# A change to a kernel

A Trainium2 kernel in raw Bass. Each change is traced through the code before it is run; then its result is given, and at the end why.

## The inputs

From the reference program:

~~~python
D_MODEL = 2048
BATCH = 1
SEQ = 256
DEPTH = 1
HEAD_DIM = 128
N_ATT_HEADS = 8
N_KV_GROUPS = 2
HEADS_PER_GROUP = N_ATT_HEADS // N_KV_GROUPS
ATT_WIDTH = N_ATT_HEADS * HEAD_DIM
KV_WIDTH = N_KV_GROUPS * HEAD_DIM
N_CONV_GROUPS = 8
CONV_WIDTH = N_CONV_GROUPS * HEAD_DIM
MIX_WIDTH = ATT_WIDTH + CONV_WIDTH
N_MIX_GROUPS = N_ATT_HEADS + N_CONV_GROUPS
N_BRANCH = 3
CMP_BLOCK = 32
CMP_STRIDE = 16
CMP_HIDDEN = 512
SLC_BLOCK = 64
N_SELECT = 16
WINDOW = 512
Q_BLOCK = 128
CONV_K = 3
PEER_HEADS = 8
N_KEYS = 128
N_EXPERTS = N_KEYS * N_KEYS
PEER_QDIM = 256
PEER_HALF = PEER_QDIM // 2
PEER_TOPK = 16
TOKEN_CHUNK = 128
ALPHA = (2.0 * DEPTH) ** 0.25
BETA = (8.0 * DEPTH) ** -0.25
LN_EPS = 1e-5
RMS_EPS = 1e-6
NEG_INF = -1e30
FORCE_BONUS = 1e4
SPLIT_SIZES = (ATT_WIDTH, KV_WIDTH, KV_WIDTH, KV_WIDTH, KV_WIDTH, KV_WIDTH, KV_WIDTH,
               N_ATT_HEADS * N_BRANCH, CONV_WIDTH, CONV_WIDTH, CONV_WIDTH)
IN_WIDTH = sum(SPLIT_SIZES)
def setup_inputs(seed: int = 0) -> dict:
    key = jax.random.key(seed)
    ks = jax.random.split(key, 24)
    L, D = DEPTH, D_MODEL
    nrm = lambda k, shape, sc: jax.random.normal(k, shape, jnp.float32) * sc
    col_scale = np.concatenate([
        np.ones(ATT_WIDTH), np.ones(KV_WIDTH), np.full(KV_WIDTH, BETA), np.ones(KV_WIDTH),
        np.full(KV_WIDTH, BETA), np.ones(KV_WIDTH), np.full(KV_WIDTH, BETA),
        np.ones(N_ATT_HEADS * N_BRANCH), np.full(CONV_WIDTH, BETA), np.ones(CONV_WIDTH),
        np.ones(CONV_WIDTH)]).astype(np.float32)
    return {
        'x': nrm(ks[0], (BATCH, SEQ, D), 1.0),
        'w_in': nrm(ks[1], (L, D, IN_WIDTH), D ** -0.5) * jnp.asarray(col_scale),
        'cmp_k_pos': nrm(ks[2], (L, CMP_BLOCK, HEAD_DIM), 0.1),
        'cmp_k_w1': nrm(ks[3], (L, CMP_BLOCK * HEAD_DIM, CMP_HIDDEN), (CMP_BLOCK * HEAD_DIM) ** -0.5),
        'cmp_k_b1': nrm(ks[4], (L, CMP_HIDDEN), 0.01),
        'cmp_k_w2': nrm(ks[5], (L, CMP_HIDDEN, HEAD_DIM), CMP_HIDDEN ** -0.5),
        'cmp_v_pos': nrm(ks[6], (L, CMP_BLOCK, HEAD_DIM), 0.1),
        'cmp_v_w1': nrm(ks[7], (L, CMP_BLOCK * HEAD_DIM, CMP_HIDDEN), (CMP_BLOCK * HEAD_DIM) ** -0.5),
        'cmp_v_b1': nrm(ks[8], (L, CMP_HIDDEN), 0.01),
        'cmp_v_w2': nrm(ks[9], (L, CMP_HIDDEN, HEAD_DIM), CMP_HIDDEN ** -0.5),
        'conv_w': nrm(ks[10], (L, CONV_K, CONV_WIDTH), 0.5),
        'head_norm_g': 1.0 + nrm(ks[11], (L, MIX_WIDTH), 0.02),
        'w_out': nrm(ks[12], (L, MIX_WIDTH, D), BETA * MIX_WIDTH ** -0.5),
        'ln1_g': 1.0 + nrm(ks[13], (L, D), 0.02),
        'ln1_b': nrm(ks[14], (L, D), 0.01),
        'w_query': nrm(ks[15], (L, D, PEER_HEADS * PEER_QDIM), D ** -0.5),
        'sub_keys': nrm(ks[16], (L, PEER_HEADS, 2, N_KEYS, PEER_HALF), PEER_HALF ** -0.5),
        'expert_u': nrm(ks[17], (L, N_EXPERTS, D), D ** -0.5),
        'expert_v': nrm(ks[18], (L, N_EXPERTS, D), BETA),
        'ln2_g': 1.0 + nrm(ks[19], (L, D), 0.02),
        'ln2_b': nrm(ks[20], (L, D), 0.01),
    }
def setup_inputs(seed=0):
    import zlib
    import numpy as np
    out = dict(_drawn_inputs(seed))
    spreads = {}
    factors = {'cmp_k_pos': 3.051, 'cmp_k_b1': 31.207, 'cmp_v_b1': 2.96, 'ln2_g': 8.508, 'ln2_b': 16.746}
    for name, (base, spread) in spreads.items():
        noise = np.random.default_rng([zlib.crc32(name.encode()), seed]).standard_normal(out[name].shape)
        drawn = base * np.exp(spread * noise) if base else spread * noise
        out[name] = __import__('jax').numpy.asarray(drawn.astype(out[name].dtype))
    for name, factor in factors.items():
        out[name] = (out[name] * factor).astype(out[name].dtype)
    return out
~~~

## The kernel

This version passes the check below. Parts that the changes do not touch are left out, as marked.

~~~python
import concourse.bass as bass
from concourse import mybir
F32 = mybir.dt.float32
# ... lines 4 to 9 stand in the diff
P = 128
D = 2048
SEQ = 256
KC = D // P
# ... lines 14 to 21 left out
B0 = U0 + CONV_W
C0 = B0 + CONV_W
NCMP = (SEQ - 32) // 16 + 1
CHID = 512
# ... lines 26 to 33 stand in the diff
V0_PICKS = TOPK * PH
PE_PICKS = V0_PICKS + TOPK
# ... lines 36 to 52 stand in the diff
JOBS = [(0, (0,)), (1, (0,)), (0, (1,)), (1, (1,))] + [(h, (0, 1)) for h in range(2, PH)]
QBANK = (4, 2)
SBANK = (7, 6)
ALPHA = 2.0 ** 0.25
# ... lines 57 to 72 left out
ORDER = item_table()
# ... lines 74 to 79 left out
def O(j, i):
    return ITEM["O", j, i]
# ... lines 82 to 95 left out
def build(nc, x, w_in, cmp_k_pos, cmp_k_w1, cmp_k_b1, cmp_k_w2, cmp_v_pos, cmp_v_w1, cmp_v_b1, cmp_v_w2,
# ... lines 97 to 106 left out
    def at(name, shape, dt, offset=None):
        n = 2 if dt is BF16 else 4
        for s in shape[1:]:
            n *= s
        if offset is None:
            offset, top[0] = top[0], top[0] + (n + 31) // 32 * 32
        assert offset + n <= nc.sbuf_usable_end, name
        return nc.alloc_sbuf_tensor_at(name, shape, dt, offset=offset)
    K = 1024
    o_act = top[0]
# ... lines 117 to 122 left out
    o_ring = top[0]
    w_ring = at("w_ring", [P, 4, 8, 256], F32, o_ring)
    oc = o_ring + 16 * K
    top[0] = oc + 128 * K
    xh = at("xh", [P, 2, D], F32, oc + 16 * K)
# ... lines 128 to 179 left out
    w2 = at("w2", [P, 2, 4, HD], F32, oc + 58 * K)
    gw_hl = at("gw_hl", [P, KC, 64], F32R, oc + 48 * K)
    gw = at("gw", [P, KC, 24], F32, oc + 52 * K)
    g_raw = at("g_raw", [56, SEQ], F32, oc + 54 * K)
    hT = at("hT", [P, KC, HTW], F32, o_act)
    mixr = at("mixr", [P, KC, P], F32, o_act + 16 * K + 512)
# ... lines 186 to 194 stand in the diff
        for s in shape[1:]:
            n *= s
        t = at(name, shape, dt, rpos[0])
        rpos[0] += (n + 31) // 32 * 32
        assert rpos[0] <= oc + 112 * K, name
# ... lines 200 to 211 left out
    o_lo = top[0]
    w_lo = at("w_lo", [P, RING, 512], F32R)
    eid = at("eid", [P, NU, TOPK], U32, o_lo)
    b_val = at("b_val", [P, NU, TOPK], F32, o_lo + 1 * K)
    b_id = at("b_id", [P, 2, NU, TOPK], F32, o_lo + 2 * K)
    u_dot = at("u_dot", [P, NU, TOPK], F32, o_lo + 4 * K)
    gate = at("gate", [P, NU, TOPK], F32, o_lo + 5 * K)
    n_max = at("n_max", [P, NU], F32, o_lo + 6 * K)
    g_sum = at("g_sum", [P, NU], F32, o_lo + 6 * K + 64)
    g_inv = at("g_inv", [P, NU], F32, o_lo + 6 * K + 128)
    l2st = at("l2st", [P, 2, 4, 6], F32, o_lo + 6 * K + 192)
    l2mv = at("l2mv", [P, 2, 2], F32, o_lo + 6 * K + 384)
    l2rs = at("l2rs", [P, 2], F32, o_lo + 6 * K + 416)
    l2nb = at("l2nb", [P, 1], F32, o_lo + 6 * K + 480)
    eps2 = at("eps2", [P, 1], F32, o_lo + 6 * K + 448)
    qp = at("qp", [P, 2, 2, HTW], F32, o_lo + 6 * K + 512)
# ... lines 228 to 245 stand in the diff
    ident = at("ident", [P, P], F32)
    ident_a = at("ident_a", [P, P], F32)
    iota_key = at("iota_key", [P, NKEY], F32)
    iota_row = at("iota_row", [P, FD], F32)
    iota16 = iota_key[:, 0:16]
# ... lines 251 to 259 left out
    bank = [psum_all[:, i, :] for i in range(8)]
    names = """s_ident s_const s_small s_cw2 s_skeys s_lnrow s_ln2row s_out
        tr_done tr_hi tr_lo params_T params_ok s_gw gw_hi_ok gw_ready gate_mm graw_ok gateT_mm gsum_ok gate_sig gates_ok
        blk_raw blk_hi_ok blk_ready hid_mm hraw_ok hsum_mm hid_ready hidT_mm hidT_ok cmp_mm cmp_ok
        hi_done lo_done slot_used acc_act acc_dve
        qk_done biased exps probs_ready pt_done pt_act pt_dve o_done y_att
        squared y_conv norm_mm rms_ok mixf_ready mix_hi_ok mix_ready
# ... lines 267 to 273 stand in the diff
    s_wh = [nc.alloc_semaphore(f"s_wh{i}") for i in range(4)]
    s_w1 = [nc.alloc_semaphore(f"s_w1_{i}") for i in range(5)]
# ... lines 276 to 281 stand in the diff
        n = 1
        for s in shape:
            n *= s
        names_ = "abc"[:len(shape)]
        if len(shape) == 1:
            return bank[i][:, 0:n]
        return bank[i][:, 0:n].rearrange("p (%s) -> p %s" % (" ".join(names_), " ".join(names_)),
                                         **dict(zip(names_, shape)))
    def raw_item(n):
        key = ORDER[n]
# ... lines 292 to 298 left out
        before = [m for m in range(n) if JOBS[m][0] % 2 == JOBS[n][0] % 2]
        return before[-1] + 1 if before else 0
    def gb_count(n):
        return sum(1 for h, ts in JOBS[:n + 1] if 0 in ts)
    def query_done(n):
        h, ts = JOBS[n]
# ... lines 305 to 310 left out
    def _(sp):
        def load_x(q):
            sp.dma_start(xh[:, :, 512 * q:512 * q + 512], x_v[:, :, 512 * q:512 * q + 512]).then_inc(s_x[q], 16)
        def load_tile(n):
# ... lines 315 to 317 left out
            if n >= 4:
                sp.wait_ge(S["lo_done"], chunk_end(n - 4))
# ... lines 320 to 335 left out
        def load_wq(j, q):
            for n in range(2):
                sp.dma_start(wq_ring[j % 2][:, q, 2 * n:2 * n + 2, :],
                             wq_v[:, 4 * q + 2 * n:4 * q + 2 * n + 2, 512 * j:512 * j + 512]
                             ).then_inc((s_wa, s_wb)[j % 2][q], 16)
        for j in range(4):
            for r in range(4):
                sp.wait_ge(S["lo_done"], chunk_end(2 * TILES + 4 * j + r - 4))
                k = KORD[j][4 * r]
                for m in range(2):
                    sp.dma_start(wo_ring[:, r, 2 * m:2 * m + 2, :],
                                 wout_v[:, k + 2 * m:k + 2 * m + 2, 512 * j:512 * j + 512]).then_inc(s_w[r], 16)
                if j == 2:
                    sp.wait_ge(S["sk_mm"], 4)
# ... lines 350 to 372 stand in the diff
                         ).then_inc(S["s_ln2row"], 16)
        sp.wait_ge(S["final_ok"], 1)
        last = TOPK * NU - 1
        sp.wait_ge(s_v[last % RV], 16 * (last // RV + 1))
        sp.dma_start(out_v[:, 0, :], y0[:, :]).then_inc(S["s_out"], 16)
        for q in range(4):
            sp.wait_ge(S["final_ok"], q + 2)
            sp.dma_start(out_v[:, 1, 512 * q:512 * q + 512], xh[:, 1, 512 * q:512 * q + 512]).then_inc(S["s_out"], 16)
        sp.wait_ge(S["s_out"], 16 * 5)
    @block.gpsimd
    def _(pool):
# ... lines 384 to 397 left out
        for dst, src in small:
            pool.dma_start(dst, src).then_inc(S["s_small"], 16)
# ... lines 400 to 448 left out
        pool.wait_ge(S["slot_used"], done(21))
        pool.dma_start(skeys[:, :, :], sub_keys[0].rearrange("h c n d -> n (h c) d")).then_inc(S["s_skeys"], 16)
        def gather_u(n, k):
            m = TOPK * n + k
            if k == 0:
# ... lines 454 to 466 stand in the diff
                pool.wait_ge(S["wq_used"], 12)
            if m == EARLY_V:
                pool.wait_ge(S["wq_used"], 16)
            if RV <= m < PE_PICKS + RV:
                pool.wait_ge(S["v_used"], m - RV + 1)
            if m >= PE_PICKS + RV:
                pool.wait_ge(S["v_dve"], m - RV - PE_PICKS + 1)
# ... lines 474 to 485 stand in the diff
                for k in range(EARLY_V):
                    gather_v(0, k)
        sent = TOPK * AHEAD
        for m in range(EARLY_V, TOPK * NU):
            while sent < min(TOPK * NU, TOPK * AHEAD + (m + 1) * 5 // 4):
# ... lines 491 to 498 left out
    def _(pe):
        def t_slot(t, c):
# ... lines 501 to 519 left out
            ins.then_inc(S["slot_used"], 1)
# ... lines 521 to 531 left out
        def c_slot(q):
# ... lines 533 to 540 left out
            nc.tensor.matmul(acc[0:30, :], blk_hl[:, kv, j, 0:30], w_lo[:, n % RING, :], start=False, stop=False,
                             skip_group_check=True).then_inc(S["slot_used"], 1)
# ... lines 543 to 647 left out
        def query_mm(n, c, k):
            h, ts = JOBS[n]
            j = h // 2
            cols = slice(0 if 0 in ts else P + 2, SEQ + 2 if 1 in ts else P + 2)
# ... lines 652 to 661 left out
        def scores_of(n):
            h, ts = JOBS[n]
# ... lines 664 to 670 left out
            if same_bank_before(n):
                pe.wait_ge(S["score_ok"], same_bank_before(n))
# ... lines 673 to 678 left out
            pe.wait_ge(S["stT_ok"], 2 if 1 in ts else 1)
# ... lines 680 to 688 left out
        units = (4, 4, 6, 6, 8, 8, 8, 8)
# ... lines 690 to 698 left out
        nc.tensor.transpose(bank[2][:, 104:136], lnrow[0:32, :], ident[0:32, 0:32]).then_inc(S["params_T"], 1)
# ... lines 700 to 790 left out
        def transpose_stats(t, b):
            pe.wait_ge(S["std_ok"], t + 1)
            pe.wait_ge(S["mean_ok"], t + 1)
            nc.tensor.transpose(bank[b][0:2, 0:P], st2[:, t, :], ident[:, :]).then_inc(S["st_mm"], 1)
# ... lines 795 to 812 left out
        for n in range(2, len(JOBS)):
            pe.wait_ge(S["qp_ok"], same_bank_before(n))
            pe.wait_ge(S["gb_ok"], gb_count(same_bank_before(n) - 1))
            for c in range(2):
                for k in range(KC):
                    query_mm(n, c, k)
                if c == 0 and n > 2:
# ... lines 820 to 846 stand in the diff
            if t and f < FD - RD:
                ins.then_inc(S["dense_used"], 1)
        def sums_back(t):
            src = (sum0, sum1)[t]
# ... lines 851 to 862 stand in the diff
                                           ident_a[:, :], start=False, stop=True, skip_group_check=True)
                ins.then_inc(S["t0_part"], 1)
                pe.wait_ge(S["dense_ok"], NG_T)
# ... lines 866 to 873 stand in the diff
                                       v_slot[m % RV][:, P * c:P * c + P], ident[:, :], is_transpose=True,
                                       start=(m in (0, V0_PICKS) and c % 4 == 0), stop=False, skip_group_check=True)
            ins.then_inc(S["v_used"], 1)
        for b in range(TOPK - 5, NG_T):
            dense_rows(1, b)
        pe.wait_ge(S["dense_ok"], 2 * NG_T)
        pe.wait_ge(S["part_ok"], 2)
        for f in range(FD):
# ... lines 882 to 884 left out
            pe.wait_ge(s_d[f % RD], 16 * (f // RD + 1))
# ... lines 886 to 888 left out
        for m in range(SPLIT, TOPK * NU):
            if m == SPLIT + 6:
                pe.wait_ge(S["v_dve"], SPLIT - PE_PICKS)
                for q in range(2):
                    nc.tensor.matmul(bank[q][:, :], ident[:, :], xh[:, 1, 512 * q:512 * q + 512], start=False, stop=False)
            pe.wait_ge(s_v[m % RV], 16 * (m // RV + 1))
            for q in range(2):
                ins = nc.tensor.matmul(bank[q][:, :], diag[:, m % TOPK, :], v_slot[m % RV][:, 512 * q:512 * q + 512],
                                       start=False, stop=(m == TOPK * NU - 1))
                if m == TOPK * NU - 1:
                    ins.then_inc(S["t1_left"], 1)
            if m < TOPK * NU - 1:
                ins.then_inc(S["v_left"], 1)
    @block.scalar
    def _(act):
        at_item = [0]
        def hi_to(end):
            while at_item[0] < end:
                n = at_item[0]
                key = ORDER[n]
                if key[0] == "C":
                    if key[1] % 2 == 0:
                        act.wait_ge(s_w1[key[1] // 2 % 5], 16 * (key[1] // 10 + 1))
# ... lines 912 to 917 left out
                if n >= RING:
                    act.wait_ge(S["slot_used"], n - RING + 1)
                nc.scalar.activation(w_hi[:, n % RING, :], raw_item(n), ACT.Copy).then_inc(S["hi_done"], 1)
# ... lines 921 to 925 left out
        def tile_out(t, dst, src, scale=1.0):
            act.wait_ge(S["slot_used"], done(t))
            nc.scalar.activation(dst, src, ACT.Copy, scale=scale).then_inc(S["acc_act"], 1)
# ... lines 929 to 941 left out
        def block_hi(kv):
            act.wait_ge(S["blk_raw"], kv + 1)
            nc.scalar.activation(blk_hl[:, kv, :, 0:30], blk[:, :, :], ACT.Copy).then_inc(S["blk_hi_ok"], 1)
        def hidden_raw(kv):
            act.wait_ge(S["hid_mm"], kv + 1)
            nc.scalar.activation(hraw[0:62, kv, :], bank[(2, 4)[kv]][0:62, :], ACT.Copy).then_inc(S["hraw_ok"], 1)
# ... lines 948 to 951 left out
        def expo(g, r, part):
# ... lines 953 to 961 left out
            if part == 2:
                for t in range(2):
                    ins = nc.scalar.activation(scc[:, t, 0:NCMP], scc[:, t, 0:NCMP], ACT.Exp,
                                               bias=nmx[:, 4 + t:5 + t], accum_out=sums[:, 4 + t:5 + t])
# ... lines 966 to 970 left out
        def att_out(g, r):
# ... lines 972 to 974 left out
            nc.scalar.activation(y_sb[:, r, :], bank[6][:, 0:SEQ], ACT.Copy).then_inc(S["y_att"], 1)
# ... lines 976 to 991 left out
        def mix_att(g):
            act.wait_ge(S["mixf_ready"], (1, 2)[g])
            nc.scalar.activation(mix_hi[:, R * g:R * g + R, :], y_sb[:, 0:4, :], ACT.Copy).then_inc(S["mix_hi_ok"], 1)
# ... lines 995 to 1006 left out
        nc.scalar.activation(gw_hl[:, :, 0:24], gw[:, :, :], ACT.Copy).then_inc(S["gw_hi_ok"], 1)
        hi_to(20)
        block_hi(1)
        for t in range(2, TILES):
            for c in range(8):
# ... lines 1012 to 1014 left out
                if (t, c) == (3, 7):
                    act.wait_ge(S["gate_mm"], 1)
                    nc.scalar.activation(g_raw[0:56, :], bank[3][0:56, 0:SEQ], ACT.Copy).then_inc(S["graw_ok"], 1)
# ... lines 1018 to 1095 left out
        for n in range(4):
            hi_to(O(1, 4 + n))
            act.wait_ge(S["sk_mm"], n + 1)
            nc.scalar.activation(skT[:, 4 * n:4 * n + 4, :].rearrange("p a n -> p (a n)"), bank[2 + n][:, :],
                                 ACT.Copy).then_inc(S["sk_ok"], 1)
# ... lines 1101 to 1103 left out
        def row_out(t, k0, k1, b, ready):
            act.wait_ge(S["yt_mm"], ready)
            for k in range(k0, k1):
                ins = nc.scalar.activation(hT[:, k, TCOL[t]], bank[b][:, 128 * (k - k0):128 * (k - k0) + 128], ACT.Copy,
                                           scale=lncol[:, k:k + 1])
            ins.then_inc(S["hT_act"], 1)
        def root_of(t):
            act.wait_ge(S["var_ok"], t + 1)
            nc.scalar.activation(st2[:, t, 1:2], lnmv[:, t, 1:2], ACT.Sqrt, bias=eps[:, 1:2]).then_inc(S["std_ok"], 1)
        def stats_out(t, b):
            act.wait_ge(S["st_mm"], t + 1)
            nc.scalar.activation(stT[0:2, t, :], bank[b][0:2, 0:P], ACT.Copy).then_inc(S["stT_ok"], 1)
        def query_out(n):
            h, ts = JOBS[n]
            b = h % 2
            cols = slice(0 if 0 in ts else P + 2, SEQ + 2 if 1 in ts else P + 2)
# ... lines 1120 to 1123 left out
        def gb_out(n):
            b = JOBS[n][0] % 2
            act.wait_ge(S["gb_mm"], gb_count(n))
            nc.scalar.activation(gb[0:2, b, :].rearrange("p (c n) -> p c n", c=2),
                                 psum_all[0:2, QBANK[b]:QBANK[b] + 2, 384:512], ACT.Copy).then_inc(S["gb_ok"], 1)
# ... lines 1129 to 1137 stand in the diff
        root_of(0)
        query_out(0)
        stats_out(0, 6)
        gb_out(0)
        score_out(0)
        def expo_gate(n):
            act.wait_ge(S["ids_ok"], n + 2)
            nc.scalar.activation(b_val[:, n, :], b_val[:, n, :], ACT.Exp, bias=n_max[:, n:n + 1],
                                 scale=lnrs[:, n // PH:n // PH + 1], accum_out=g_sum[:, n:n + 1]).then_inc(S["exp_ok"], 1)
        def gelu_unit(n):
            act.wait_ge(S["dots_done"], TOPK * (n + 1))
            nc.scalar.activation(u_dot[:, n, :], u_dot[:, n, :], ACT.Gelu_apprx_tanh).then_inc(S["gelu_ok"], 1)
        def scaled(m):
            n, k = divmod(m, TOPK)
            if k == 0:
                act.wait_ge(S["coef_ok"], n + 1)
            act.wait_ge(s_v[m % RV], 16 * (m // RV + 1))
            nc.scalar.activation(v_slot[m % RV][:, :], v_slot[m % RV][:, :], ACT.Copy, scale=gate[:, n, k:k + 1]
                                 ).then_inc(S["v_scaled"], 1)
        def sums_out(t):
            act.wait_ge(*((S["t0_part"], 1), (S["v_used"], PE_PICKS))[t])
            for q in range(4):
                ins = nc.scalar.activation((sum0, sum1)[t][:, 4 * q:4 * q + 4, :].rearrange("p c t -> p (c t)"),
                                           bank[(4, 0)[t] + q][:, :], ACT.Copy)
            ins.then_inc(S["part_ok"], 1)
# ... lines 1163 to 1173 left out
        for n in range(2, len(JOBS)):
            query_out(n)
            if 0 in JOBS[n][1]:
                gb_out(n)
            score_out(n)
            if n in (5, 7, 8):
                expo_gate((5, 7, 8).index(n))
# ... lines 1181 to 1248 stand in the diff
            ins = nc.scalar.activation(diag[:, k, :], ident[:, :], ACT.Copy, scale=gate[:, NU - 1, k:k + 1])
        ins.then_inc(S["diag_ok"], 1)
        for t in range(2):
            root(t)
    @block.vector
    def _(dve):
        V = nc.vector
# ... lines 1256 to 1267 left out
        def blocks(kv):
            dve.wait_ge(S["slot_used"], done(kv))
            for g in range(NG):
                for hh in range(2):
                    src = bank[kv][:, 256 * g + 16 * hh:256 * g + 16 * hh + 240].rearrange("p (n s) -> p s n", s=16)
# ... lines 1273 to 1281 left out
        def bias(g, r):
# ... lines 1283 to 1296 left out
            V.tensor_scalar(nmx[:, :], mx[:, :], -1.0, None, ALU.mult).then_inc(S["biased"], 1)
        def scale(g, r):
# ... lines 1299 to 1314 left out
        def conv_in(t):
            dve.wait_ge(S["slot_used"], done(t))
# ... lines 1317 to 1329 left out
        def conv_out(t):
            pair = (t - 2) % 10 // 9
            dve.wait_ge(S["slot_used"], done(t))
# ... lines 1333 to 1350 left out
        def out_rows(j):
            acc = (6, 0)[j % 2]
            dve.wait_ge(S["slot_used"], O(j, KC - 1) + 1)
            for b in range(2):
                cols = xh[:, b, 512 * j:512 * j + 512]
# ... lines 1356 to 1379 left out
        for t in range(2, TILES):
            for c in range(8):
                lo_to(T(t, c))
                first = 2 if t < 10 else 5
# ... lines 1384 to 1481 left out
        def last_row(t):
            cols = xh[:, t, 1536:2048]
            V.scalar_tensor_tensor(cols, cols, ALPHA, bank[t][:, :], ALU.mult, ALU.add).then_inc(S["row3_ok"], 1)
            dve.drain()
            V.bn_stats(lnst[:, t, 3, :], cols)
        def mean_of(t):
# ... lines 1488 to 1490 left out
            V.tensor_scalar(st2[:, t, 0:1], lnmv[:, t, 0:1], -1.0, None, ALU.mult).then_inc(S["mean_ok"], 1)
# ... lines 1492 to 1501 left out
        dve.wait_ge(S["slot_used"], N_ITEMS)
        last_row(0)
        dve.wait_ge(S["yt_mm"], 5)
        V.tensor_tensor(hT[:, 14:16, TCOL[0]], bview(2, 2, P), lncol[:, 14:16].unsqueeze(2).to_broadcast([P, 2, P]), ALU.mult
                        ).then_inc(S["hT_dve"], 1)
        mean_of(0)
        inverse_std(0)
        dve.wait_ge(S["s_lnrow"], 16)
# ... lines 1510 to 1516 stand in the diff
            for a in range(2):
                V.max_index(t_idx[:, a, 0:8], t_val[:, a, 0:8], src[:, a, :])
            V.tensor_tensor(cand2[:, 0:4, :].rearrange("p a (h b) -> p (a h) b", h=2),
                            t_val[:, 0, 0:8].unsqueeze(2).to_broadcast([P, 8, 8]),
                            t_val[:, 1, 0:8].unsqueeze(1).to_broadcast([P, 8, 8]), ALU.add)
# ... lines 1522 to 1542 left out
            for a in range(2):
                V.tensor_reduce(b_id[:, a, 0, 0:8], eq[:, a, 0:8, 0:8], AX.X, ALU.add)
            dve.drain()
            V.scalar_tensor_tensor(eid[:, 0, 0:8], b_id[:, 0, 0, 0:8], float(NKEY), b_id[:, 1, 0, 0:8], ALU.mult, ALU.add
                                   ).then_inc(S["ids_ok"], 1)
        def ids(n):
# ... lines 1549 to 1555 stand in the diff
            for a in range(2):
                V.max_index(t_idx[:, a, 0:8], t_val[:, a, 0:8], src[:, a, :])
                V.match_replace(rs2[:, a, :], t_val[:, a, 0:8], src[:, a, :], -3.0e38)
# ... lines 1559 to 1595 left out
            new = slice(0 if n else 8, TOPK)
            V.scalar_tensor_tensor(eid[:, n, new], b_id[:, 0, n, new], float(NKEY), b_id[:, 1, n, new], ALU.mult, ALU.add
                                   ).then_inc(S["ids_ok"], 1)
        def dot(n, k):
            m = TOPK * n + k
# ... lines 1601 to 1631 stand in the diff
            V.scalar_tensor_tensor(xh[:, 1, :], v_slot[m % RV][:, :], gate[:, n, k:k + 1], xh[:, 1, :], ALU.mult, ALU.add)
            dve.drain().then_inc(S["v_dve"], 1)
        def add_right(m):
            n, k = divmod(m, TOPK)
            dve.wait_ge(s_v[m % RV], 16 * (m // RV + 1))
# ... lines 1637 to 1652 left out
        for n in range(NU):
            for k in range(TOPK):
# ... lines 1655 to 1657 left out
                if (n, k) == (0, 1):
                    dve.wait_ge(S["t1_mm"], 4)
                    last_row(1)
                    mean_of(1)
                if (n, k) in IDS_AT:
                    ids(IDS_AT[n, k])
                if (n, k) == (0, 8):
                    inverse_std(1)
                    dve.wait_ge(S["yt_mm"], 9)
# ... lines 1667 to 1686 stand in the diff
                    V.bn_stats(l2st[:, 0, q, :], bank[4 + q][:, :])
                stats_of(0)
            if m == TOPK * NU - 8:
# ... lines 1690 to 1694 left out
                V.scalar_tensor_tensor(y0[:, :], y0[:, :], l2rs[:, 0:1], ln2b_sb[:, :], ALU.mult, ALU.add
                                       ).then_inc(S["final_ok"], 1)
            if m == TOPK * NU - 3:
                dve.wait_ge(S["t1_sum"], 2)
# ... lines 1699 to 1704 left out
        for q in (2, 3, 0, 1):
            if q < 2:
                dve.wait_ge(S["t1_left"], q + 1)
# ... lines 1708 to 1710 left out
        for q in range(4):
            cols = slice(512 * q, 512 * q + 512)
# ... lines 1713 to 1715 left out
            V.scalar_tensor_tensor(xh[:, 1, cols], xh[:, 1, cols], l2rs[:, 1:2], ln2b_sb[:, cols], ALU.mult, ALU.add
                                   ).then_inc(S["final_ok"], 1)
# ... lines 1718 to 1736 left out
~~~

## The check

Each version is built for the chip and then run in the instruction-level simulator with its race detector on. The run must end, and the outputs must be finite and agree with the reference within bounds. A version can fail by a data race, a semaphore race, a deadlock, NaN or inf, wrong values, a read of memory that it has not written, or a refusal by the build. The simulator fills memory that was never written with NaN and refuses most reads of bytes that still belong to an earlier tile.

## Change 1, to the kernel above

~~~diff
--- before.py
+++ after.py
@@ -4,6 +4,7 @@
 F32R = mybir.dt.float32r
 BF16 = mybir.dt.bfloat16
 U32 = mybir.dt.uint32
+I32 = mybir.dt.int32
 ALU = mybir.AluOpType
 ACT = mybir.ActivationFunctionType
 AX = mybir.AxisListType
@@ -26,8 +27,9 @@
 NKEY = 128
 TOPK = 16
 NU = 16
-RU = 8
-RV = 7
+RU = 6
+RX = 2
+RV = 6
 AHEAD = 4
 EARLY_V = 4
 PH = 8
@@ -36,17 +38,22 @@
 RD = 8
 SPLIT = TOPK * NU - 12
 HALF = D // 2
-FD = 40
-FA = 24
+FD = 32
 ROWS = (NKEY - FD) * NKEY
 SUM0_AT = 8
 G_TOK = 8
 NG_T = P // G_TOK
-PICKS = (P, P - 2 * TOPK)
-IDS_AT = {(0, 4): 1, (8, 9): 10, (9, 1): 11, (9, 9): 12, (10, 1): 13, (10, 9): 14, (11, 1): 15}
-IDS_AT.update({(n, 1): n + 1 for n in range(1, 9)})
+XORD = [*range(8), *range(16, 32), *range(8, 16)]
+XIDS = {8: PH + 1, 24: NU + 1, **{16 + i: PH + 2 + i for i in range(PH)}}
+X_FIRST = 16
+BUILD0_AT = V0_PICKS - NG_T
+PICKS0_AT = BUILD0_AT - 8
+BUILD1_AT = V0_PICKS + 5
+IDS_AT = {(0, 4): 1, (7, 9): 9, (8, 1): 10, (8, 6): 11, (8, 11): 12, (9, 1): 13, (9, 6): 14, (9, 11): 15}
+IDS_AT.update({(n, 1): n + 1 for n in range(1, 8)})
 UNIT_AT = {(64 * (n - 3) + 4) // 5 + 4: n for n in range(4, 13)}
-HOT0_AT = {178 + 5 * b // 2: b for b in range(NG_T)}
+HOT0_AT = {196 + 5 * b // 4: b for b in range(NG_T)}
+WEIGH0_AT = {max(HOT0_AT) + 2 + i: NG_T - 2 + i for i in range(2)}
 HOT1_AT = {14 * TOPK + 5 + 3 * b // 2: b for b in range(NG_T)}
 HTW = SEQ + 2
 TCOL = (slice(0, P), slice(P + 2, SEQ + 2))
@@ -186,9 +193,12 @@
     skeys = at("skeys", [P, 16, P], F32, oc + 64 * K)
     ln_g = at("ln_g", [P, D], F32, oc + 118 * K)
     ln_b = at("ln_b", [P, D], F32, oc + 56 * K)
+    hT2 = at("hT2", [P, KC, SEQ], F32, o_act)
+    uT = at("uT", [P, 2, 4, P], F32, oc + 48 * K)
+    wst = at("wst", [P, FD, 2, P], F32, oc + 96 * K)
     wo_ring = at("wo_ring", [P, 4, 4, 512], F32, o_ring)
     wq_ring = [at(f"wq_ring{i}", [P, 4, 4, 512], F32, (oc + 64 * K, oc + 32 * K)[i]) for i in range(2)]
-    scores = at("scores", [P, 16, 2, NKEY], F32, oc + 112 * K)
+    scores = at("scores", [P, 2, PH, 2, NKEY], F32, oc + 112 * K)
     rpos = [oc + 104 * K]
     def rtmp(name, shape, dt=F32):
         n = 4
@@ -228,18 +238,19 @@
     stT = at("stT", [2, 2, P], F32, o_lo + 11 * K)
     pickT = at("pickT", [P, 2, 3, P], F32, o_lo + 6 * K + 512)
     hot1 = at("hot1", [P, 2, G_TOK, FD], F32, o_lo + 9 * K + 512)
-    hot2 = at("hot2", [P, 2, G_TOK, NKEY], F32, o_act + 8 * K)
-    dense0 = at("dense0", [P, FD, P], F32, oc + 96 * K)
-    dense1 = [at("dense1a", [P, FA, P], F32, oc + 116 * K), at("dense1b", [P, FD - FA, P], F32, oc + 16 * K)]
+    hot2 = at("hot2", [P, 2, G_TOK, NKEY], F32, oc + 56 * K)
+    kept = at("kept", [P, TOPK], I32, o_lo + 11 * K + 512)
     y0 = at("y0", [P, D], F32, oc + 96 * K)
     skT = at("skT", [P, 16, P], F32, oc + 96 * K)
     o_u = o_act + 16 * K + 512
-    u_home = [o_u + 16 * K, o_u + 24 * K] + [o_ring + 8 * K * i for i in range(4)] + [o_u, o_u + 8 * K]
-    v_home = [oc + 64 * K + 8 * K * i for i in range(4)] + [oc + 32 * K, oc + 40 * K, o_act]
+    u_home = [o_u + 16 * K, o_u + 24 * K] + [o_ring + 8 * K * i for i in range(4)]
+    v_home = [oc + 64 * K + 8 * K * i for i in range(4)] + [oc + 32 * K, oc + 40 * K]
     u_slot = [at(f"u_slot{i}", [P, D], F32, u_home[i]) for i in range(RU)]
+    x_slot = [at(f"x_slot{i}", [P, D], F32, o_u + 8 * K * i) for i in range(RX)]
     v_slot = [at(f"v_slot{i}", [P, D], F32, v_home[i]) for i in range(RV)]
+    d_slot = x_slot + [u_slot[(TOPK * NU - RU + i) % RU] for i in range(RU)]
     diag = at("diag", [P, TOPK, P], F32, oc + 56 * K)
-    sum0 = at("sum0", [P, KC, P], F32, oc + 56 * K)
+    sum0 = at("sum0", [P, KC, P], F32, o_act)
     sum1 = at("sum1", [P, KC, P], F32, oc + 48 * K)
     ln2g_sb = at("ln2g_sb", [P, D], F32, oc + 48 * K)
     ln2b_sb = at("ln2b_sb", [P, D], F32, o_act + 8 * K)
@@ -267,7 +278,7 @@
         row3_ok var_ok std_ok mean_ok st_mm stT_ok yt_mm hT_act hT_dve h1_ok t1_mm s_lnb
         sk_mm sk_ok wq_used q_mm qp_ok gb_mm gb_ok score_mm score_ok
         ids_ok exp_ok dots_done gelu_ok coef_ok diag_ok v_used v_dve eps2_ok var2_ok std2_ok
-        t0_part part_ok v_scaled v_left pick_mm pick_ok hot_ok key_ok dense_mm dense_ok dense_used t0_sum t1_sum t1_left final_ok""".split()
+        h2_mm h2_ok ut_mm ut_ok xs_mm xa_ok weight_ok t0_part part_ok v_scaled v_left pick_mm pick_ok hot_ok key_ok dense_mm dense_ok dense_used t0_sum t1_sum t1_left final_ok""".split()
     S = {n: nc.alloc_semaphore(n) for n in names}
     s_w = [nc.alloc_semaphore(f"s_w{i}") for i in range(4)]
     s_x = [nc.alloc_semaphore(f"s_x{i}") for i in range(4)]
@@ -276,6 +287,7 @@
     s_wa = [nc.alloc_semaphore(f"s_wa{i}") for i in range(4)]
     s_wb = [nc.alloc_semaphore(f"s_wb{i}") for i in range(4)]
     s_u = [nc.alloc_semaphore(f"s_u{i}") for i in range(RU)]
+    s_xu = [nc.alloc_semaphore(f"s_xu{i}") for i in range(RX)]
     s_v = [nc.alloc_semaphore(f"s_v{i}") for i in range(RV)]
     s_d = [nc.alloc_semaphore(f"s_d{i}") for i in range(RD)]
     def bview(i, *shape):
@@ -350,23 +362,34 @@
                     sp.wait_ge(S["y_conv"], 4)
                     sp.wait_ge(S["norm_mm"], 8)
                     load_wq(0, r)
+        sp.wait_ge(S["slot_used"], O(3, 7) + 1)
+        load_wq(1, 0)
+        load_wq(1, 2)
         sp.wait_ge(S["slot_used"], N_ITEMS)
         sp.dma_start(ln_b[:, :], ln1_b.partition_broadcast(P).rearrange("p a d -> p (a d)")).then_inc(S["s_lnb"], 16)
-        for q in range(3):
-            load_wq(1, q)
+        load_wq(1, 1)
         sp.wait_ge(S["h1_ok"], 1)
         load_wq(1, 3)
         for j in range(2, 4):
             for q in range(4):
                 sp.wait_ge(S["wq_used"], 4 * (j - 2) + q + 1)
                 load_wq(j, q)
+        sp.wait_ge(S["wq_used"], 12)
+        sp.wait_ge(S["t1_mm"], 4)
+        for i in range(FD):
+            if i >= RX:
+                sp.wait_ge(S["ut_mm"], 4 * (i - RX + 1))
+            first = ROWS + NKEY * XORD[i]
+            sp.dma_start(x_slot[i % RX][:, :], expert_u[0][first:first + NKEY, :]).then_inc(s_xu[i % RX], 16)
         for f in range(FD):
-            if f < RD:
-                sp.wait_ge(S["dots_done"], TOPK * NU - RU + f + 1)
+            if f < RX:
+                sp.wait_ge(S["ut_mm"], 4 * (FD - RX + f + 1))
+            elif f < RD:
+                sp.wait_ge(S["dots_done"], TOPK * NU - RD + f + 1)
             else:
                 sp.wait_ge(S["dense_used"], f - RD + 1)
             first = ROWS + NKEY * f
-            sp.dma_start(u_slot[f % RD][:, :], expert_v[0][first:first + NKEY, :]).then_inc(s_d[f % RD], 16)
+            sp.dma_start(d_slot[f % RD][:, :], expert_v[0][first:first + NKEY, :]).then_inc(s_d[f % RD], 16)
         sp.wait_ge(S["dots_done"], TOPK * NU)
         for row, src in ((ln2g_sb, ln2_g), (ln2b_sb, ln2_b)):
             sp.dma_start(row[:, :], src.partition_broadcast(P).rearrange("p a d -> p (a d)")
@@ -454,13 +477,13 @@
                 pool.wait_ge(S["ids_ok"], n + 2 if n else 1)
             if m == 8:
                 pool.wait_ge(S["ids_ok"], 2)
-            if 2 <= m <= 6:
-                pool.wait_ge(S["t1_mm"], min(m - 1, 4))
+            if 2 <= m <= 5:
+                pool.wait_ge(S["t1_mm"], m - 1)
             if m >= RU:
                 pool.wait_ge(S["dots_done"], m - RU + 1)
             nc.gpsimd.indirect_dma_start(out=u_slot[m % RU][:, :], out_offset=None, in_=expert_u[0],
-                                         in_offset=bass.IndirectOffsetOnAxis(ap=eid[:, n, k:k + 1], axis=0)
-                                         ).then_inc(s_u[m % RU], 16)
+                                         in_offset=bass.IndirectOffsetOnAxis(ap=eid[:, n, k:k + 1], axis=0),
+                                         bounds_check=ROWS - 1, oob_is_err=False).then_inc(s_u[m % RU], 16)
         def gather_v(n, k):
             m = TOPK * n + k
             if m == 0:
@@ -474,12 +497,8 @@
                 if m - RV >= SPLIT:
                     pool.wait_ge(S["v_left"], m - RV - SPLIT + 1)
             src = bass.IndirectOffsetOnAxis(ap=eid[:, n, k:k + 1], axis=0)
-            if n < NU - 2:
-                nc.gpsimd.indirect_dma_start(out=v_slot[m % RV][:, :], out_offset=None, in_=expert_v[0], in_offset=src,
-                                             bounds_check=ROWS - 1, oob_is_err=False).then_inc(s_v[m % RV], 16)
-            else:
-                nc.gpsimd.indirect_dma_start(out=v_slot[m % RV][:, :], out_offset=None, in_=expert_v[0], in_offset=src
-                                             ).then_inc(s_v[m % RV], 16)
+            nc.gpsimd.indirect_dma_start(out=v_slot[m % RV][:, :], out_offset=None, in_=expert_v[0], in_offset=src,
+                                         bounds_check=ROWS - 1, oob_is_err=False).then_inc(s_v[m % RV], 16)
         for m in range(TOPK * AHEAD):
             gather_u(m // TOPK, m % TOPK)
             if m == TOPK * AHEAD - 9:
@@ -820,27 +839,25 @@
                     scores_of(n - 1)
         scores_of(len(JOBS) - 1)
         def pick_transposes(t):
-            pe.wait_ge(S["coef_ok"], (PH, NU - 2)[t])
-            n = PICKS[t]
-            units = slice(PH * t, PH * t + n // TOPK)
+            pe.wait_ge(S["weight_ok"], PH * (t + 1))
+            units = slice(PH * t, PH * t + PH)
             for i, src in enumerate((b_id[:, 0, units, :], b_id[:, 1, units, :], b_val[:, units, :])):
-                ins = nc.tensor.transpose(bank[(2, 6)[t]][0:n, P * i:P * i + P], src.rearrange("p n k -> p (n k)"), ident[:, :])
+                ins = nc.tensor.transpose(bank[(3, 6)[t]][:, P * i:P * i + P], src.rearrange("p n k -> p (n k)"), ident[:, :])
             ins.then_inc(S["pick_mm"], 1)
         def dense_rows(t, b):
-            g, n = NG_T * t + b, PICKS[t]
+            g = NG_T * t + b
             pe.wait_ge(S["hot_ok"], g + 1)
             if t and b % 2:
                 pe.wait_ge(S["key_ok"], (b + 1) // 2)
             if g >= 2:
                 pe.wait_ge(S["dense_ok"], g - 1)
             for i in range(G_TOK):
-                ins = nc.tensor.matmul(bank[4 * t + g % 2][:, FD * i:FD * i + FD], hot2[0:n, g % 2, i, :], hot1[0:n, g % 2, i, :],
+                ins = nc.tensor.matmul(bank[4 * t + g % 2][:, FD * i:FD * i + FD], hot2[:, g % 2, i, :], hot1[:, g % 2, i, :],
                                        start=True, stop=True, skip_group_check=True)
             ins.then_inc(S["dense_mm"], 1)
         def dense_mm(t, f):
-            src = dense0[:, f, :] if t == 0 else dense1[f >= FA][:, f - FA * (f >= FA), :]
             for q in range(4):
-                ins = nc.tensor.matmul(bank[(4 if t == 0 else 0) + q][:, :], src, u_slot[f % RD][:, 512 * q:512 * q + 512],
+                ins = nc.tensor.matmul(bank[(4 if t == 0 else 0) + q][:, :], wst[:, f, t, :], d_slot[f % RD][:, 512 * q:512 * q + 512],
                                        start=(f == 0), stop=(f == FD - 1 and (t == 0 or q >= 2)))
                 if f == FD - 1 and (t == 0 or q >= 2):
                     ins.then_inc(S[("t0_sum", "t1_sum")[t]], 1)
@@ -851,12 +868,52 @@
             for c in range(KC):
                 nc.tensor.matmul(bank[(4, 0)[t] + c // 4][:, P * (c % 4):P * (c % 4) + P], src[:, c, :], ident[:, :],
                                  is_transpose=True, start=False, stop=False, skip_group_check=True)
+        def h_transposes(i):
+            t, c0 = divmod(4 * i, KC)
+            if i >= 2:
+                pe.wait_ge(S["h2_ok"], i - 1)
+            for c in range(4):
+                ins = nc.tensor.transpose(bank[i % 2][:, P * c:P * c + P], xh[:, t, P * (c0 + c):P * (c0 + c) + P], ident[:, :])
+            ins.then_inc(S["h2_mm"], 1)
+        def u_transposes(j):
+            i, g = divmod(j, 4)
+            if g == 0:
+                pe.wait_ge(s_xu[i % RX], 16 * (i // RX + 1))
+            if j >= 2:
+                pe.wait_ge(S["ut_ok"], j - 1)
+            for c in range(4):
+                ins = nc.tensor.transpose(bank[j % 2][:, P * c:P * c + P],
+                                          x_slot[i % RX][:, 512 * g + P * c:512 * g + P * c + P], ident[:, :])
+            ins.then_inc(S["ut_mm"], 1)
+        def u_dots(j):
+            i, g = divmod(j, 4)
+            pe.wait_ge(S["ut_ok"], j + 1)
+            if g == 0 and i:
+                pe.wait_ge(S["xa_ok"], i)
+            for c in range(4):
+                ins = nc.tensor.matmul(bank[2][:, 0:SEQ], uT[:, j % 2, c, :], hT2[:, 4 * g + c, :],
+                                       start=(g == 0 and c == 0), stop=(g == 3 and c == 3))
+            if g == 3:
+                ins.then_inc(S["xs_mm"], 1)
+        def u_step(j):
+            if j < 4 * FD:
+                u_transposes(j)
+            if 0 < j <= 4 * FD:
+                u_dots(j - 1)
+        pe.wait_ge(S["h1_ok"], 1)
+        pe.wait_ge(S["score_ok"], len(JOBS))
+        for i in range(2 * KC // 4):
+            h_transposes(i)
+        pe.wait_ge(S["h2_ok"], 2 * KC // 4)
+        for j in range(X_FIRST):
+            u_step(j)
         for m in range(PE_PICKS):
             n, k = divmod(m, TOPK)
-            if m == 80:
+            u_step(X_FIRST + m)
+            if m == PICKS0_AT:
                 pick_transposes(0)
-            if m % 2 and 93 <= m < 93 + 2 * NG_T:
-                dense_rows(0, (m - 93) // 2)
+            if BUILD0_AT <= m < V0_PICKS:
+                dense_rows(0, m - BUILD0_AT)
             if m == V0_PICKS:
                 for c in range(KC):
                     ins = nc.tensor.matmul(bank[4 + c // 4][:, P * (c % 4):P * (c % 4) + P], xh[:, 0, P * c:P * c + P],
@@ -866,8 +923,8 @@
             if m == V0_PICKS + 2:
                 pe.wait_ge(S["part_ok"], 1)
                 pick_transposes(1)
-            if m >= V0_PICKS + 5:
-                dense_rows(1, m - V0_PICKS - 5)
+            if m >= BUILD1_AT:
+                dense_rows(1, m - BUILD1_AT)
             pe.wait_ge(S["v_scaled"], m + 1)
             for c in range(KC):
                 ins = nc.tensor.matmul(bank[(4 if n < PH else 0) + c // 4][:, P * (c % 4):P * (c % 4) + P],
@@ -1129,9 +1186,9 @@
         def score_out(n):
             h, ts = JOBS[n]
             act.wait_ge(S["score_mm"], n + 1)
-            if h == 3:
+            if 1 in ts:
                 act.wait_ge(S["h1_ok"], 1)
-            nc.scalar.activation(scores[:, 2 * h + ts[0]:2 * h + ts[-1] + 1, :, :],
+            nc.scalar.activation(scores[:, ts[0]:ts[-1] + 1, h, :, :],
                                  bview(SBANK[h % 2], 2, 2, NKEY)[:, ts[0]:ts[-1] + 1, :, :], ACT.Copy
                                  ).then_inc(S["score_ok"], 1)
         row_out(0, 12, 14, 3, 4)
@@ -1181,68 +1238,72 @@
                 gelu_unit((5, 7, 8).index(n))
         def picks_out(t):
             act.wait_ge(S["pick_mm"], t + 1)
-            n = PICKS[t]
             if t:
-                nc.scalar.activation(pickT[0:n, 0, 1, :], bank[6][0:n, P:2 * P], ACT.Copy, scale=-1.0)
-            nc.scalar.activation(pickT[0:n, t, :, :].rearrange("p a t -> p (a t)"), bank[(2, 6)[t]][0:n, 0:3 * P], ACT.Copy
+                nc.scalar.activation(pickT[:, 0, 1, :], bank[6][:, P:2 * P], ACT.Copy, scale=-1.0)
+            nc.scalar.activation(pickT[:, t, :, :].rearrange("p a t -> p (a t)"), bank[(3, 6)[t]][:, 0:3 * P], ACT.Copy
                                  ).then_inc(S["pick_ok"], 1)
         def key_rows(b):
-            g, n = NG_T + b, PICKS[1]
+            g = NG_T + b
             act.wait_ge(S["dense_mm"], g - 1)
             for i in range(G_TOK):
-                nc.scalar.activation(hot2[0:n, g % 2, i, :], iota_key[0:n, :], ACT.Abs,
-                                     bias=pickT[0:n, 0, 1, G_TOK * b + i:G_TOK * b + i + 1])
+                nc.scalar.activation(hot2[:, g % 2, i, :], iota_key[:, :], ACT.Abs,
+                                     bias=pickT[:, 0, 1, G_TOK * b + i:G_TOK * b + i + 1])
             act.drain()
-            nc.scalar.activation(hot2[0:n, g % 2, :, :], hot2[0:n, g % 2, :, :], ACT.Relu, bias=iota_key[0:n, 1:2], scale=-1.0
+            nc.scalar.activation(hot2[:, g % 2, :, :], hot2[:, g % 2, :, :], ACT.Relu, bias=iota_key[:, 1:2], scale=-1.0
                                  ).then_inc(S["key_ok"], 1)
-        def dense_out(t, b):
-            g = NG_T * t + b
-            act.wait_ge(S["dense_mm"], g + 1)
-            cols = slice(G_TOK * b, G_TOK * b + G_TOK)
-            src = bview(4 * t + g % 2, G_TOK, FD).rearrange("p t f -> p f t")
-            if t == 0:
-                nc.scalar.activation(dense0[:, :, cols], src, ACT.Copy
-                                     ).then_inc(S["dense_ok"], 1)
-            else:
-                nc.scalar.activation(dense1[0][:, :, cols], src[:, 0:FA, :], ACT.Copy)
-                nc.scalar.activation(dense1[1][:, :, cols], src[:, FA:FD, :], ACT.Copy
-                                     ).then_inc(S["dense_ok"], 1)
-        def build_out(b):
-            if b == 8:
-                gelu_unit(14)
-            if b % 2 == 0:
-                if b == 0:
-                    act.drain()
-                key_rows(b + 1)
-            dense_out(1, b)
+        def h_out(i):
+            t, c0 = divmod(4 * i, KC)
+            act.wait_ge(S["h2_mm"], i + 1)
+            nc.scalar.activation(hT2[:, c0:c0 + 4, P * t:P * t + P], bview(i % 2, 4, P), ACT.Copy).then_inc(S["h2_ok"], 1)
+        def u_out(j):
+            act.wait_ge(S["ut_mm"], j + 1)
+            nc.scalar.activation(uT[:, j % 2, :, :], bview(j % 2, 4, P), ACT.Copy).then_inc(S["ut_ok"], 1)
+        def u_gelu(i):
+            act.wait_ge(S["xs_mm"], i + 1)
+            if i in XIDS:
+                act.wait_ge(S["ids_ok"], XIDS[i])
+            nc.scalar.activation(wst[:, XORD[i], :, :].rearrange("p a t -> p (a t)"), bank[2][:, 0:SEQ], ACT.Gelu_apprx_tanh
+                                 ).then_inc(S["xa_ok"], 1)
+        def u_step(j):
+            if j < 4 * FD:
+                u_out(j)
+            if j and j % 4 == 0 and j <= 4 * FD:
+                u_gelu(j // 4 - 1)
         def unit(n):
             expo_gate(n)
             gelu_unit(n)
         act.wait_ge(S["eps2_ok"], 1)
+        for i in range(2 * KC // 4):
+            h_out(i)
+        for j in range(X_FIRST):
+            u_step(j)
         unit(3)
         for m in range(PE_PICKS):
             if m in UNIT_AT:
                 unit(UNIT_AT[m])
-            if m == V0_PICKS + 1:
-                unit(13)
+                if UNIT_AT[m] == 12:
+                    for n in range(13, NU):
+                        expo_gate(n)
+            if m == V0_PICKS + 4:
+                gelu_unit(13)
+            u_step(X_FIRST + m)
+            if m == PICKS0_AT:
+                picks_out(0)
             scaled(m)
-            if m == 80:
-                picks_out(0)
-            if m % 2 and 93 <= m < 93 + 2 * NG_T:
-                dense_out(0, (m - 93) // 2)
             if m == V0_PICKS - 1:
                 sums_out(0)
             if m == V0_PICKS + 2:
                 picks_out(1)
-                expo_gate(14)
-                expo_gate(15)
-            if m >= V0_PICKS + 5:
-                build_out(m - V0_PICKS - 5)
-        for b in range(TOPK - 5, NG_T):
-            build_out(b)
-            if b == NG_T - 4:
-                sums_out(1)
-        gelu_unit(15)
+            if m >= BUILD1_AT and (m - BUILD1_AT) % 2 == 0:
+                if m == BUILD1_AT:
+                    act.drain()
+                key_rows(m - BUILD1_AT + 1)
+        for b in range(PE_PICKS - BUILD1_AT, NG_T):
+            if b % 2 == 0:
+                key_rows(b + 1)
+        sums_out(1)
+        for n in (14, 15):
+            gelu_unit(n)
         act.wait_ge(S["coef_ok"], NU)
         act.wait_ge(S["dense_used"], SUM0_AT + 1)
         for k in range(SPLIT % TOPK, TOPK):
@@ -1510,7 +1571,7 @@
         token_major(0, 0)
         def first_ids():
             dve.wait_ge(S["score_ok"], 1)
-            src = scores[:, 0, :, :]
+            src = scores[:, 0, 0, :, :]
             for a in range(2):
                 V.max(t_val[:, a, 0:8], src[:, a, :])
             dve.drain()
@@ -1549,7 +1610,7 @@
             t, h = divmod(n, PH)
             if 1 <= n < PH:
                 dve.wait_ge(S["score_ok"], h + 1 if h < 2 else h + 3)
-            src = scores[:, 2 * h + t, :, :]
+            src = scores[:, t, h, :, :]
             for a in range(2):
                 V.max(t_val[:, a, 0:8], src[:, a, :])
             dve.drain()
@@ -1601,31 +1662,45 @@
             dve.wait_ge(s_u[m % RU], 16 * (m // RU + 1))
             V.scalar_tensor_tensor(u_slot[m % RU][:, :], u_slot[m % RU][:, :], 1.0, xh[:, n // PH, :], ALU.mult, ALU.mult,
                                    accum_out=u_dot[:, n, k:k + 1]).then_inc(S["dots_done"], 1)
-        def gates_of(n):
+        def weights_of(n):
             dve.wait_ge(S["exp_ok"], n + 1)
             V.reciprocal(g_inv[:, n:n + 1], g_sum[:, n:n + 1])
+            dve.drain()
+            V.tensor_scalar(b_val[:, n, :], b_val[:, n, :], g_inv[:, n:n + 1], None, ALU.mult).then_inc(S["weight_ok"], 1)
+        def gates_of(n):
             dve.wait_ge(S["gelu_ok"], n + 1)
             dve.drain()
-            V.scalar_tensor_tensor(b_val[:, n, :], u_dot[:, n, :], g_inv[:, n:n + 1], b_val[:, n, :], ALU.mult, ALU.mult)
-            dve.drain()
-            V.scalar_tensor_tensor(gate[:, n, :], b_id[:, 0, n, :], float(NKEY - FD) if n < NU - 2 else float(NKEY),
-                                   b_val[:, n, :], ALU.is_lt, ALU.mult).then_inc(S["coef_ok"], 1)
+            V.tensor_scalar(kept[:, :], b_id[:, 0, n, :], float(NKEY - FD), -1.0, ALU.is_lt, ALU.mult)
+            V.tensor_tensor(gate[:, n, :], u_dot[:, n, :], b_val[:, n, :], ALU.mult)
+            dve.drain()
+            V.tensor_tensor(gate[:, n, :].bitcast(I32), gate[:, n, :].bitcast(I32), kept[:, :], ALU.bitwise_and
+                            ).then_inc(S["coef_ok"], 1)
         def hot_rows(t, b):
-            g, n = NG_T * t + b, PICKS[t]
+            g = NG_T * t + b
             cols = slice(G_TOK * b, G_TOK * b + G_TOK)
             if b == 0:
                 dve.wait_ge(S["pick_ok"], t + 1)
             if g >= 2:
                 dve.wait_ge(S["dense_mm"], g - 1)
-            row, key, coef = (pickT[0:n, t, i, cols].unsqueeze(2) for i in range(3))
-            V.tensor_tensor(hot1[0:n, g % 2, :, :], iota_row[0:n, :].unsqueeze(1).to_broadcast([n, G_TOK, FD]),
-                            row.to_broadcast([n, G_TOK, FD]), ALU.is_equal)
+            row, key, coef = (pickT[:, t, i, cols].unsqueeze(2) for i in range(3))
+            V.tensor_tensor(hot1[:, g % 2, :, :], iota_row[:, :].unsqueeze(1).to_broadcast([P, G_TOK, FD]),
+                            row.to_broadcast([P, G_TOK, FD]), ALU.is_equal)
             if t == 0 or b % 2 == 0:
-                V.tensor_tensor(hot2[0:n, g % 2, :, :], iota_key[0:n, :].unsqueeze(1).to_broadcast([n, G_TOK, NKEY]),
-                                key.to_broadcast([n, G_TOK, NKEY]), ALU.is_equal)
-            dve.drain()
-            V.tensor_tensor(hot1[0:n, g % 2, :, :], hot1[0:n, g % 2, :, :], coef.to_broadcast([n, G_TOK, FD]), ALU.mult
+                V.tensor_tensor(hot2[:, g % 2, :, :], iota_key[:, :].unsqueeze(1).to_broadcast([P, G_TOK, NKEY]),
+                                key.to_broadcast([P, G_TOK, NKEY]), ALU.is_equal)
+            dve.drain()
+            V.tensor_tensor(hot1[:, g % 2, :, :], hot1[:, g % 2, :, :], coef.to_broadcast([P, G_TOK, FD]), ALU.mult
                             ).then_inc(S["hot_ok"], 1)
+            if b >= 2:
+                weigh(t, b - 2)
+        def weigh(t, b):
+            g = NG_T * t + b
+            if b == 0:
+                dve.wait_ge(S["xa_ok"], FD)
+            dve.wait_ge(S["dense_mm"], g + 1)
+            cols = wst[:, :, t, G_TOK * b:G_TOK * b + G_TOK]
+            V.tensor_tensor(cols, bview(4 * t + g % 2, G_TOK, FD).rearrange("p t f -> p f t"), cols, ALU.mult
+                            ).then_inc(S["dense_ok"], 1)
         def add_row(m):
             n, k = divmod(m, TOPK)
             dve.wait_ge(s_v[m % RV], 16 * (m // RV + 1))
@@ -1667,20 +1742,30 @@
                     for half in range(2):
                         token_major(1, half)
                     dve.drain().then_inc(S["h1_ok"], 1)
-                if n and k == (10 if n < NU - 2 else 2):
+                if n and n <= 12 and k == 10:
+                    weights_of(n - 1)
+                if (n, k) == (13, 4):
+                    for u in range(12, NU):
+                        weights_of(u)
+                if n and n < NU - 1 and k == 10:
                     gates_of(n - 1)
                 m = TOPK * n + k
                 if m in HOT0_AT:
                     hot_rows(0, HOT0_AT[m])
+                if m in WEIGH0_AT:
+                    weigh(0, WEIGH0_AT[m])
                 if m in HOT1_AT:
                     hot_rows(1, HOT1_AT[m])
         for b in range(len(HOT1_AT), NG_T):
             hot_rows(1, b)
+        for b in (NG_T - 2, NG_T - 1):
+            weigh(1, b)
         V.tensor_scalar(xh[:, 1, :], xh[:, 1, :], ALPHA, None, ALU.mult)
         dve.drain()
         for m in range(PE_PICKS, TOPK * NU):
             if m == PE_PICKS + TOPK:
-                gates_of(NU - 1)
+                for u in (NU - 2, NU - 1):
+                    gates_of(u)
             if m == TOPK * NU - 10:
                 for q in range(4):
                     dve.wait_ge(S["t0_sum"], q + 1)
~~~

### Trace

1. Hunks in order.
- Constants: I32 is added. RU becomes 6, RX 2, RV 6, FD 32, ROWS 96*128=12288. The IDS_AT, HOT0_AT, WEIGH0_AT, XORD and XIDS schedules are new.
- Memory: `hT2` 16K at o_act, `uT` 4K at oc+48K, `wst` 32K at oc+96K, `scores` t-major at oc+112K, `hot2` at oc+56K, `kept`, `x_slot` at o_u, and `sum0` at o_act. The u and v rings shrink.
- Semaphores: h2_*, ut_*, xs_mm, xa_ok, weight_ok, s_xu.
- SP: earlier wq loads, the x_slot stream, and `d_slot` for the dense rows.
- Pool: both gathers are bounds-checked, with new ring depths.
- PE: `h_transposes`, `u_transposes` (banks 0,1), `u_dots` (bank 2), picks of t=0 in bank 3, and u_step folded into the V loop.
- ACT: `h_out`, `u_out`, `u_gelu` with XIDS waits, and key_rows.
- DVE: `weights_of`, a bitwise mask in `gates_of`, and `weigh` into wst.

2. Layout of `wst` against `scores` and the temporaries. Row f of wst takes 1K at oc+(96+f)K. Rows 16..23 cover scores of t=0, rows 24..31 cover scores of t=1 head f-24, and rows 8..15 cover the rtmp region at oc+104K. XORD visits 0..7, 16..31, 8..15. Position 8 (f=16) waits for ids_ok 9, which is first_ids plus ids(0)..ids(7), so every t=0 score has been read. Position 16+i waits for PH+2+i, and position 24 for 17. The overlaps are protected by these waits. They also make ACT depend on DVE progress, which is followed in step 6.

3. PSUM banks. Does u_transposes in banks 0,1 meet dense_rows(0)? Transposes end at j=127, which is m=111. At m=112, u_dots(127) waits `ut_ok` 128, and then dense_rows(0,0) writes bank 0. Bank 2 is guarded by `pe.wait_ge(S["xa_ok"], i)`. V accumulation for t=1 enters banks 0..3 at m=128, after `pe.wait_ge(S["dense_ok"], NG_T)`. Those orders hold.

4. hT2 covers hT. PE waits for `score_ok` of all JOBS before h_transposes, so the queries are done, and h1_ok follows token_major on DVE. hT2 is written only after h2_mm. x_slot loads wait for wq_used 12 and t1_mm 4, where gathers into the same bytes used to wait for t1_mm 4.

5. Legality of the mask. `kept` is I32 and receives 0 or -1. The AND is done on bitcast 32-bit views with I32 output, and raw-bit mode makes AND exact per the Trainium skill's page on DVE scalar operands and raw-bit mode. A drain separates its writers from it. The all-zero mask also clears a stale value.

6. Progress with the new waits, first XIDS entry. On ACT, the loop at m runs `u_step(X_FIRST + m)` before `scaled(m)`. At m=20, j=36, and 36//4-1=8, so u_gelu(8) executes `act.wait_ge(S["ids_ok"], XIDS[8])` with value 9. ACT has scaled rows 0..19, so v_scaled=20.

7. PE at that moment. It can run u_step(36), which gives xs_mm 9, and then stops at `pe.wait_ge(S["v_scaled"], m + 1)` with value 21. Rows 0..19 were consumed, so v_used=20.

8. Pool at that moment. RV is 6. gather_v(25) needs v_used 25-6+1=20, which is met. gather_v(26) needs 21, which is not. Before gather_v(26), the printed loop `while sent < min(TOPK * NU, TOPK * AHEAD + (m + 1) * 5 // 4)` gives 64+27*5//4=64+33=97. Gathers u 0..96 are therefore sent; index 97 would be sent only with m=27 (64+35=99), after gather_v(26). The body of the while is left out, but the bound is printed.

9. DVE at that moment. What raises ids_ok to 9? Gather of unit n waits for `ids_ok` n+2, which confirms that ids(n) yields n+2, so ids(7) yields 9. IDS_AT places ids(n+1) at (n,1): (1,1) runs ids(2), and (6,1) runs ids(7). Position (6,1) is m=97.

10. Does dot(6,1) precede ids(7) in that trip? Lines 1655 to 1657 are left out. Everything after them in the body is printed: last_row, mean_of, ids, inverse_std, token_major, weights, gates, hot rows, weigh. No call of dot appears there, so the dot call must be in the three hidden lines, ahead of `if (n, k) in IDS_AT`. dot(6,1) waits on `s_u[97 % 6]` for 16*(97//6+1)=16*17, the gather of index 97, which Pool has not issued.

11. The cycle is: ACT (u_gelu 8) waits for ids_ok 9. DVE is at dot 97, before ids(7), with ids_ok 8. It waits for gather u 97. Pool is at gather_v(26) and waits for v_used 21. PE waits for v_scaled 21, which ACT gives only after u_gelu(8). Can something bypass it? Pool issues in program order and each of the other engines runs its own program in order; no other line increments ids_ok or v_used. The old code had RV=7 and no ids wait on ACT in this loop, apart from expo_gate.

12. Is anything met earlier? unit(3) needs 64 dots, and 64 plus early sends suffice. unit(4) at m=17 needs 80 dots; Pool blocked at gather_v(23) has sent 64+24*5//4=94. DVE gates_of(3) at (4,10)=74 needs unit(3), which is done; gates_of(4) at (5,10)=90 needs unit(4), done at m=17. So the kernel does arrive at m=20.

13. Later places, briefly. XIDS 16 at m=52 needs dot 113, with u sent to 64+59*5//4=137, which is ample. XIDS 24 at m=84 needs dot 155, with 64+91*5//4=177. HOT0 at dot 198 needs PE m=112, and unit(12) at m=120 needs 208 dots, for which hot row 9 needs dense_mm 8 at m=119; that order works. Only position 8 is short, by one gather.

14. Weighing. The shortage is a matter of counts and program order, so it holds on every schedule. It rests on the dot call preceding the ids call, which the printed body implies. No certain earlier fault was found. The forecast is a four-engine wait cycle at ACT's m=20.

Verdict before the run: it deadlocks (chance of passing: 9 in 100).

### Result

The version read memory that it had not written, or went out of bounds.

~~~text
RuntimeError: Attempt to read data for sbuf tensor stT_138 (id: 95) accessed memory that's potentially conflicting with
  - kept_142 (line 121, 
~~~

## Trying a fix

The message, cut after kept_142's "line 121,", reports a read of stT_138 on bytes conflicting with kept_142. stT holds 2*128*4 = 1024 bytes from o_lo+11K; the change's `kept` holds 64 from 11K+512, exactly `stT[:, 1, 0:16]`. `gates_of(0)` at (1,10) writes kept, while ids(2) has awaited only score_ok 5 of 10. Likely the left-out lines of `scores_of` read stT for later jobs. The mask needs bytes dead then. The gap before stT belongs to hot1, live during later gates. `u_dot[:, n, :]` is dead after the product, so it can hold the mask, with a drain between. Trace steps 6 to 11 show a separate wait cycle; running ids(7) at (6,0) needs gather 96, already sent, instead of 97. That schedule slip is mended too.

~~~diff
--- before.py
+++ after.py
@@ -51,5 +51,5 @@
 BUILD1_AT = V0_PICKS + 5
 IDS_AT = {(0, 4): 1, (7, 9): 9, (8, 1): 10, (8, 6): 11, (8, 11): 12, (9, 1): 13, (9, 6): 14, (9, 11): 15}
-IDS_AT.update({(n, 1): n + 1 for n in range(1, 8)})
+IDS_AT.update({(n, 0): n + 1 for n in range(1, 8)})
 UNIT_AT = {(64 * (n - 3) + 4) // 5 + 4: n for n in range(4, 13)}
 HOT0_AT = {196 + 5 * b // 4: b for b in range(NG_T)}
@@ -240,5 +240,4 @@
     hot1 = at("hot1", [P, 2, G_TOK, FD], F32, o_lo + 9 * K + 512)
     hot2 = at("hot2", [P, 2, G_TOK, NKEY], F32, oc + 56 * K)
-    kept = at("kept", [P, TOPK], I32, o_lo + 11 * K + 512)
     y0 = at("y0", [P, D], F32, oc + 96 * K)
     skT = at("skT", [P, 16, P], F32, oc + 96 * K)
@@ -1671,8 +1670,10 @@
             dve.wait_ge(S["gelu_ok"], n + 1)
             dve.drain()
-            V.tensor_scalar(kept[:, :], b_id[:, 0, n, :], float(NKEY - FD), -1.0, ALU.is_lt, ALU.mult)
             V.tensor_tensor(gate[:, n, :], u_dot[:, n, :], b_val[:, n, :], ALU.mult)
             dve.drain()
-            V.tensor_tensor(gate[:, n, :].bitcast(I32), gate[:, n, :].bitcast(I32), kept[:, :], ALU.bitwise_and
+            kept = u_dot[:, n, :].bitcast(I32)
+            V.tensor_scalar(kept, b_id[:, 0, n, :], float(NKEY - FD), -1.0, ALU.is_lt, ALU.mult)
+            dve.drain()
+            V.tensor_tensor(gate[:, n, :].bitcast(I32), gate[:, n, :].bitcast(I32), kept, ALU.bitwise_and
                             ).then_inc(S["coef_ok"], 1)
         def hot_rows(t, b):
~~~

The mask no longer touches stT, costs no space, and every printed read of unit n's u_dot precedes it. ids(7) now follows dot 96, and Pool has sent 0..96 before blocking at gather_v(26), so ids_ok reaches 9. That count has no slack. Remaining risks are the left-out lines around dot and ids, an integer write through a bitcast view, and a further overlap or race among the many moved buffers. The odds lean towards passing. Chance of passing: 62 in 100.

The patched version passed the check.

The run confirms that the two mends together pass; neither mend was run alone, and no version ran on a chip. Placing the mask in `u_dot[:, n, :]` cures the overlap, at the price of one more drain in each `gates_of`. The change's aim stays whole. Moving the ids calls rests on the left-out dot call standing before ids. Before `gates_of(0)`, the wait for `exp_ok` 1 already implies six scored jobs, beyond the five that ids(2) awaited, so four of the ten may still have to read stT. That `scores_of` holds that read stays an inference, because its lines are left out.

## Why change 1 failed

One owner for live bytes decides the case; the rule comes from the message and the layout. Before the change no mask buffer existed. For the second fault, a wait must not need a gather that can be issued only after the waiting engine moves on.

A chip could compute wrong values too. The mask value -1 has all bits set, an fp32 NaN, and would reach the statistics of second-half tokens if written before the last read. No chip run shows it.

The trace in hindsight. Step 1 lists `kept`, but no step placed it. Step 5 checked the AND and its drain but not the bytes of the mask, and step 12 looked for earlier trouble only in waits. Its conclusion that the kernel arrives at m=20 is false, and so is the forecast of step 14 for this run: the run stopped at the read of stT. The write after dot 26 comes long before the cycle at dot 97.

The cycle of steps 6 to 11 recounts correctly. That dot precedes ids is inferred from the printed body. By that same order step 13 has a harmless slip: hot row 9 stands at 207, after dot 207, so the 208 dots need hot rows only up to 8, at 206, and with it `dense_mm` 7 at m=118.

This second fault never showed in a run, since the memory fault came first.

To carry over. When a change adds a small buffer at a hand-chosen offset, compute its byte range and find every buffer that overlaps it, whatever base it is placed from. Then see that each write which reuses the bytes is ordered after the last read of what they held. A deadlock found late in the program does not excuse skipping this.
